# A change to a kernel

A Trainium2 kernel in raw Bass. Each change is traced through the code before it is run; then its result is given, and at the end why.

## The inputs

From the reference program:

~~~python
D_MODEL = 1024
BATCH = 1
SEQ = 256
DEPTH = 2
N_MIXERS = 2
HEAD_DIM = 64
N_Q_HEADS = D_MODEL // HEAD_DIM
N_KV_HEADS = N_Q_HEADS // 4
GQA_GROUP = N_Q_HEADS // N_KV_HEADS
WINDOW = 128
BLOCK = 128
ROT_DIM = HEAD_DIM // 4
ROPE_THETA = 500000.0
LRU_WIDTH = D_MODEL
LRU_BLOCKS = 4
LRU_BLOCK_W = LRU_WIDTH // LRU_BLOCKS
CONV_WIDTH = 4
CONV_LEFT = 2
LRU_C = 8.0
N_EXPERTS = 16
EXPERT_FF = D_MODEL
CAPACITY_FACTOR = 2
LN_EPS = 1e-5
ALPHA = (2 * DEPTH) ** 0.25
BETA = (8 * DEPTH) ** -0.25
N_ATTN_LAYERS = (DEPTH + 1) // 2
N_LRU_LAYERS = DEPTH // 2
GRID_W = 64
CTX_LEN = 256
DEEPNORM_ALPHA = (2 * DEPTH) ** 0.25
DEEPNORM_BETA = (8 * DEPTH) ** -0.25
LN_EPS_2 = 1e-6
N_EVEN = (DEPTH + 1) // 2
N_ODD = DEPTH // 2
GLA_HEADS = 4
GLA_DK = 64
GLA_DV = 128
GLA_QK_W = GLA_HEADS * GLA_DK
GLA_V_W = GLA_HEADS * GLA_DV
GLA_GATE_RANK = 16
GLA_TAU = 16.0
GLA_CHUNK = 64
MLA_HEADS = 8
MLA_NOPE = 64
MLA_ROPE = 32
MLA_V = 64
MLA_Q_RANK = 256
MLA_KV_RANK = 128
Q_BLOCK = 128
def setup_inputs(seed=0):
    out = dict(first_inputs(seed))
    for name, value in second_inputs(seed + 1).items():
        if name != "x":
            out[name + "_2"] = value
    return out
def setup_inputs(seed=0):
    import zlib
    import numpy as np
    out = dict(_drawn_inputs(seed))
    spreads = {}
    factors = {'attn_sink': 8.0,
     'lru_b_rgate': 8.0,
     'lru_b_igate': 8.0,
     'ctx_2': 3.227,
     'ada_b_2': 4.372,
     'gla_b_2': 7.516,
     'gla_norm_g_2': 8.0,
     'mla_q_norm_g_2': 8.0,
     'mla_w_uq_2': 3.756,
     'mla_kv_norm_g_2': 8.0,
     'sgu_b_2': 4.807}
    for name, (base, spread) in spreads.items():
        noise = np.random.default_rng([zlib.crc32(name.encode()), seed]).standard_normal(out[name].shape)
        drawn = base * np.exp(spread * noise) if base else spread * noise
        out[name] = __import__('jax').numpy.asarray(drawn.astype(out[name].dtype))
    for name, factor in factors.items():
        out[name] = (out[name] * factor).astype(out[name].dtype)
    return out
~~~

## The kernel

This version passes the check below. Parts that the changes do not touch are left out, as marked.

~~~python
from contextlib import ExitStack
import numpy as np
import concourse.bass as bass
from concourse import mybir
F32 = mybir.dt.float32
U32 = mybir.dt.uint32
F32R = mybir.dt.float32r
ACT = mybir.ActivationFunctionType
ALU = mybir.AluOpType
AX = mybir.AxisListType
P = 128
D = 1024
S = 256
H = S // P
# ... lines 15 to 20 left out
SLOTS = 7
# ... lines 22 to 31 left out
PACK = P // CAP
# ... lines 33 to 37 left out
GH, GK, GV, GR, GCH = 4, 64, 128, 16, 64
GTAU = 16.0
NCH = S // GCH
# ... lines 41 to 85 left out
    same = (s_ // GCH) == (t_ // GCH)
# ... lines 87 to 89 left out
    row, col = (token // 64).astype(np.float32), (token % 64).astype(np.float32)
# ... lines 91 to 105 left out
    def tell(self, name, *events, by=1):
        self.count[name] = self.count.get(name, 0) + by
        for event in events:
            self.value[event] = (self.sem(name), self.count[name])
        return self.sem(name), by
    def after(self, *event):
        if self.counting:
            return self.value.get(event, (None, 0))
        return self.value[event]
# ... lines 115 to 117 left out
    def then_inc(self, sem, by):
        return self
# ... lines 120 to 124 left out
        self.engine, self.counting, self.passed = engine, counting, {}
# ... lines 126 to 129 left out
    def wait_ge(self, sem, value):
        if self.counting or value <= self.passed.get(id(sem), 0):
            return
        self.passed[id(sem)] = value
        self.engine.wait_ge(sem, value)
# ... lines 135 to 147 left out
        self.copy, self.activation = pick(engine.copy), pick(engine.activation)
# ... lines 149 to 151 left out
class Memory:
    def __init__(self, nc):
        self.nc, self.base, self.at = nc, -(-nc.sbuf_base // 32) * 32, 0
        self.size = (nc.sbuf_top - self.base) // 4
    def place(self, name, at, dims, dt=F32):
        n = int(np.prod(dims))
        assert at + n <= self.size, (name, at + n, self.size)
        handle = self.nc.alloc_sbuf_tensor_at(name, [P, *dims], dt, offset=self.base + 4 * at)
        return handle[tuple(slice(None) for _ in range(len(dims) + 1))]
# ... lines 161 to 169 left out
def units():
    order, occupant, state = [], {}, {"slots": list(range(SLOTS)), "at": 0}
# ... lines 172 to 182 left out
    def expert_units(layer):
        step = 0
# ... lines 185 to 197 left out
        at = state["at"] % SLOTS
# ... lines 199 to 217 left out
    for i, (name, _) in enumerate(EVEN_W):
# ... lines 219 to 227 left out
    for name, _ in ODD_W:
# ... lines 229 to 233 left out
class Program:
    def __init__(self, nc, sig, buf, dram, out, rows_dram, counting):
        self.nc, self.sig, self.B, self.d, self.out, self.rows_dram = nc, sig, buf, dram, out, rows_dram
        sig.counting, sig.count = counting, {}
# ... lines 238 to 257 left out
        at = {n: slot for n, slot, _ in self.B.units}
# ... lines 259 to 263 left out
        sig, a = self.sig, self.a
        raw, hi = self.plain(name), self.B.slot_r[self.B.place_of[f"{name}_hi"]]
        before = self.B.before_of[f"{name}_hi"]
# ... lines 267 to 273 left out
        sig, v = self.sig, self.v
# ... lines 275 to 287 left out
        for _ in range(n):
            self.pe.matmul(bank[:, 0:P], self.B.ident, self.B.ident, start=True, stop=True)
    def turn_x_tensor(self, stage, banks):
        sig, pe, x = self.sig, self.pe, self.B.x
        for half in range(H):
# ... lines 293 to 300 left out
        sig, a = self.sig, self.a
# ... lines 302 to 306 left out
        sig, v = self.sig, self.v
# ... lines 308 to 313 left out
    def out_part_tensor(self, stage, banks, y, y_event, names, free, half, tiles):
        sig, pe = self.sig, self.pe
        w = [self.plain(name).rearrange("p (t c) -> p t c", t=T) for name in names]
        rows = slice(half * P, (half + 1) * P)
# ... lines 318 to 329 left out
        sig, pe = self.sig, self.pe
# ... lines 331 to 339 left out
        sig, a, d = self.sig, self.a, self.d
        _, gain, bias, i = next(s for s in STAGES if s[0] == stage)
# ... lines 342 to 345 left out
        sig, v, B = self.sig, self.v, self.B
# ... lines 347 to 350 left out
        sig, v, B = self.sig, self.v, self.B
        x = B.x[:, half, :]
        one = slice(half, half + 1)
# ... lines 354 to 364 left out
        sig, g, B = self.sig, self.g, self.B
        one = slice(half, half + 1)
# ... lines 367 to 370 left out
        sig, v, x = self.sig, self.v, self.B.x
        for half in range(H):
# ... lines 373 to 380 left out
        sig, sp, d, B = self.sig, self.sp, self.d, self.B
        sp.dma_start(B.ident, d["k_ident"]).then_inc(*sig.tell("ident_loaded", ("ident",), by=16))
        x_rows = d["x"].rearrange("o (h p) d -> p (o h) d", p=P)
        for half in range(H):
            sp.dma_start(B.x[:, half, :], x_rows[:, half, :]).then_inc(*sig.tell(f"x{half}_loaded", ("x", "input", half), by=16))
        for name, slot, before in B.units:
# ... lines 387 to 401 left out
        for half in range(H):
# ... lines 403 to 406 left out
        sig, sp, d, B = self.sig, self.sp, self.d, self.B
# ... lines 408 to 410 left out
    def unit_parts(self, name, slot):
        d = self.d
        tiles = lambda w, c0, c: w.rearrange("(p t) n -> p t n", t=T)[:, :, c0:c0 + c]
# ... lines 414 to 422 left out
        if name.startswith("gu"):
            layer, e, k = (int(i) for i in name[2:].split("_"))
            rows = d["moe_w_gate_up"][layer][e].rearrange("(p t) n -> p t n", t=T)
            return [(slot.rearrange("p (t n) -> p t n", t=2), rows[:, 2 * k:2 * k + 2, :])]
        if name.startswith("down"):
            layer, e, k = (int(i) for i in name[4:].split("_"))
            rows = d["moe_w_down"][layer][e].rearrange("(j c s) n -> c j (s n)", j=PACK, s=2)
# ... lines 430 to 449 left out
    def feature_pair(self, stage, name, w, cols, h, bank, width=P):
        sig, pe = self.sig, self.pe
# ... lines 452 to 458 left out
    def token_half(self, stage, name, w, c, n, h, half, bank):
        sig, pe = self.sig, self.pe
        rows = slice(half * P, (half + 1) * P)
# ... lines 462 to 472 left out
    def attention_tensor(self):
        sig, pe, B, K = self.sig, self.pe, self.B, self.B.bank
# ... lines 475 to 478 left out
        for t in range(T):
            pe.wait_ge(*sig.after("weights", "qkv2", t // 2))
            pe.wait_ge(*sig.after("features", "attention", t // 2))
            for half in range(H):
                rows = slice(half * P, (half + 1) * P)
# ... lines 484 to 506 left out
        for half in range(H):
# ... lines 508 to 512 left out
        vals = B.qkv[:, :, 768 + 512:]
# ... lines 514 to 573 left out
        sig, v, B = self.sig, self.v, self.B
# ... lines 575 to 589 left out
        sig, v, B, K = self.sig, self.v, self.B, self.B.bank
# ... lines 591 to 595 left out
        v.tensor_copy(*self.take_qkv(2, 1)).then_inc(*sig.tell("vector_moved", ("qkv_taken", 2, 1)))
# ... lines 597 to 603 left out
        v.tensor_copy(*self.take_qkv(0, 1)).then_inc(*sig.tell("vector_moved", ("qkv_taken", 0, 1)))
        for c, half in ((2, 0), (2, 1), (0, 0), (0, 1)):
# ... lines 606 to 608 left out
        v.tensor_copy(B.columns, K[6][:, 0:96]).then_inc(*sig.tell("vector_moved", ("columns",)))
        v.wait_ge(*sig.after("qT_turned", 0))
        v.tensor_copy(B.qT[:, 0:2, :].rearrange("p a b -> p (a b)"), K[self.QT_BANKS[0]]).then_inc(*sig.tell("vector_moved", ("qT", 0)))
        v.wait_ge(*sig.after("qkv", 1, 1))
        v.tensor_copy(*self.take_qkv(1, 1)).then_inc(*sig.tell("vector_moved", ("qkv_taken", 1, 1)))
# ... lines 614 to 641 left out
                v.tensor_copy(B.qT[:, 4:6, :].rearrange("p a b -> p (a b)"), K[self.QT_BANKS[2]]).then_inc(*sig.tell("vector_moved", ("qT", 2)))
# ... lines 643 to 645 left out
                v.tensor_copy(B.o[:, i // 2, :], K[self.O_BANKS[i // 2 % 2]][:, 0:S]).then_inc(*sig.tell("vector_moved", ("o", i // 2)))
        self.residual_vector("attention", [K[i] for i in self.OUT_BANKS])
    def attention_scalar(self):
        sig, a, B, K, d = self.sig, self.a, self.B, self.B.bank, self.d
# ... lines 650 to 690 left out
        sig, g, B, d = self.sig, self.g, self.B, self.d
# ... lines 692 to 694 left out
        for dd in range(2):
            g.dma_start(B.w2[dd * GR:(dd + 1) * GR, dd * 256:(dd + 1) * 256], d["gla_w2_2"][0, dd]).then_inc(
                *sig.tell("gate_weights_loaded", ("w2",), by=16))
        for name, key, at in COLUMNS:
# ... lines 699 to 704 left out
        for half in range(H):
            self.norm_pool("attention", half)
    def modulation_tensor(self, layer, c):
        sig, pe, B = self.sig, self.pe, self.B
        w = self.plain(f"ada{layer}{c}").rearrange("p (t c) -> p t c", t=T)
        bank = B.bank[6 + c // 4][:, c % 4 * P:c % 4 * P + P]
# ... lines 711 to 717 left out
        sig, v, B = self.sig, self.v, self.B
# ... lines 719 to 727 left out
        sig, g, B = self.sig, self.g, self.B
# ... lines 729 to 733 left out
    def modulation_store_pool(self, layer):
        sig, g, B = self.sig, self.g, self.B
        g.wait_ge(*sig.after("ada_rows", layer))
        rows = self.rows_dram[layer].rearrange("r (c j n) -> r j c n", j=PACK, n=P)
# ... lines 738 to 745 left out
        sig, v, B = self.sig, self.v, self.B
# ... lines 747 to 758 left out
        sig, pe, B = self.sig, self.pe, self.B
        for _ in range(14):
# ... lines 761 to 788 left out
        for half in range(H):
            tokens(f"v0{half}", "ctx_kv", wk, 256, 256, half)
        yield
        for half in range(H):
# ... lines 793 to 800 left out
        for half in range(H):
# ... lines 802 to 812 left out
        for dd in range(2):
# ... lines 814 to 832 left out
        sig, v, B = self.sig, self.v, self.B
        for _ in range(6):
# ... lines 835 to 839 left out
        for _ in range(6):
            yield
        v.wait_ge(*sig.after("ctx_loaded"))
        for half in range(H):
# ... lines 844 to 852 left out
        for half in range(H):
# ... lines 854 to 887 left out
        for dd in range(2):
# ... lines 889 to 920 left out
        sig, a, B = self.sig, self.a, self.B
        for _ in range(14 + 4):
# ... lines 923 to 945 left out
        for dd in range(2):
# ... lines 947 to 962 left out
        sig, g, B, d = self.sig, self.g, self.B, self.d
        self.modulation_store_pool(0)
        for _ in range(7):
# ... lines 966 to 969 left out
        for _ in range(7):
# ... lines 971 to 973 left out
        for _ in range(4 + 5):
# ... lines 975 to 979 left out
        sig, a = self.sig, self.a
# ... lines 981 to 985 left out
        sig, v = self.sig, self.v
# ... lines 987 to 989 left out
        sig, g = self.sig, self.g
# ... lines 991 to 993 left out
        sig, v = self.sig, self.v
        self.rms_vector(f"{who}_latent", ss, KVR)
        v.wait_ge(*sig.after("root_mean", f"{who}_latent"))
        for half in range(H):
# ... lines 998 to 1000 left out
        sig, pe, B = self.sig, self.pe, self.B
        pe.wait_ge(*sig.after("latents_scaled", who))
        for half in range(H):
# ... lines 1004 to 1012 left out
        pe, B = self.pe, self.B
# ... lines 1014 to 1023 left out
        sig, a = self.sig, self.a
# ... lines 1025 to 1032 left out
        sig, v = self.sig, self.v
# ... lines 1034 to 1038 left out
        sig, pe, B, K = self.sig, self.pe, self.B, self.B.bank
# ... lines 1040 to 1045 left out
        for half in range(H):
            pe.wait_ge(*sig.after("x", BEFORE[stage], half))
        for half in range(H):
# ... lines 1049 to 1055 left out
        for half in range(H):
# ... lines 1057 to 1063 left out
        for half in range(H):
# ... lines 1065 to 1068 left out
        for half in range(H):
# ... lines 1070 to 1085 left out
        for half in range(H):
# ... lines 1087 to 1158 left out
        sig, v, B, K = self.sig, self.v, self.B, self.B.bank
# ... lines 1160 to 1175 left out
        for half in range(H):
# ... lines 1177 to 1183 left out
        for _ in range(CAP // 8):
# ... lines 1185 to 1198 left out
        for half in range(H):
# ... lines 1200 to 1203 left out
        for half in range(H):
# ... lines 1205 to 1210 left out
            v.tensor_copy(B.xs[:, t, :], K[(2, 3, 4, 0, 1)[t % 5]]).then_inc(*sig.tell("vector_moved", ("gathered", stage, t)))
        v.wait_ge(*sig.after("back_turned", stage, 1))
        v.tensor_copy(B.back[:, 2:4, :].rearrange("p a b -> p (a b)"), K[1]).then_inc(*sig.tell("vector_moved", ("back", stage, 1)))
        for half in range(H):
# ... lines 1215 to 1368 left out
    def recurrent_vector(self):
# ... lines 1370 to 1386 left out
        for pair in range(0, T, 2):
            for j in range(CW):
                for f in (pair, pair + 1):
                    tap = B.padded[:, f, j:j + S]
                    if j == 0:
                        v.wait_ge(*sig.after("lru_input", f // 2))
                        v.tensor_scalar(B.xc[:, f, :], tap, self.column("conv_w", f), self.column("conv_b", f), ALU.mult,
                                        ALU.add).then_inc(*sig.tell("convolved", ("conv", f)))
                    else:
                        v.wait_ge(*sig.after("conv", f))
                        v.scalar_tensor_tensor(B.xc[:, f, :], tap, self.column("conv_w", 8 * j + f), B.xc[:, f, :], ALU.mult,
                                               ALU.add).then_inc(*sig.tell("convolved", ("conv", f)))
        def decays(z):
            for f in range(0, T, 2):
# ... lines 1401 to 1405 left out
                v.scalar_tensor_tensor(B.R[z][:, f:f + 2, :], B.two[k], 1.0, B.R[z][:, f:f + 2, :], ALU.add, ALU.mult).then_inc(
                    *sig.tell("grown", ("grown", z)))
        def scans(z):
# ... lines 1409 to 1416 left out
            for f in range(T):
                v.wait_ge(*sig.after("scan_in", z, f))
                v.tensor_tensor_scan(B.R[z][:, f, back], B.a_buf[z][:, f, back], B.I[z][:, f, back], 0.0, ALU.mult, ALU.add).then_inc(
                    *sig.tell("scan_steps", ("scanned", z, f), ("free", "decay_room")))
                if z == 1:
                    v.wait_ge(*sig.after("scanned", 1, f))
                    v.tensor_tensor(B.R[0][:, f, :], B.R[0][:, f, :], B.R[1][:, f, :], ALU.add).then_inc(*sig.tell("lru_outputs"))
# ... lines 1424 to 1434 left out
    def recurrent_scalar(self):
# ... lines 1436 to 1440 left out
        def inputs(unit, first, job):
            for i in (0, 2):
                a.wait_ge(*sig.after("lru", unit, i))
                f, bank = first + i, self.lru_bank(job + i // 2)
                if unit in ("lru2", "lru3"):
                    a.copy(B.padded[:, f:f + 2, 2:S + 2], bank.rearrange("p (a b) -> p a b", a=2)).then_inc(
# ... lines 1447 to 1513 left out
    def modulated_vector(self, stage, banks, slot, hi, lo):
# ... lines 1515 to 1521 left out
        for half in range(H):
            v.wait_ge(*sig.after("flat_mean", stage, half))
            v.tensor_scalar(B.flat_var[:, half:half + 1], B.flat_mv[:, half, 1:2], EPS_SECOND, None, ALU.add).then_inc(
# ... lines 1525 to 1529 left out
        v.wait_ge(*sig.after("modulation", 0 if stage == "even" else 1))
        for pair in (0, 2):
            v.wait_ge(*sig.after("flat_turned", stage, pair))
            for t in (2 * pair, 2 * pair + 1):
                v.tensor_scalar(lo[:, t, :], banks[pair][:, (t % 2) * S:(t % 2 + 1) * S], B.mod[:, slot, 1, t:t + 1],
                                B.mod[:, slot, 0, t:t + 1], ALU.mult, ALU.add).then_inc(*sig.tell("modulated", ("modulated", stage, pair)))
# ... lines 1536 to 1540 left out
    def modulated_scalar(self, stage, banks, slot, hi, lo):
        sig, a, B = self.sig, self.a, self.B
        a.wait_ge(*sig.after("modulation", 0 if stage == "even" else 1))
# ... lines 1544 to 1548 left out
        for pair in range(T // 2):
            both = slice(2 * pair, 2 * pair + 2)
            a.wait_ge(*sig.after("modulated", stage, pair))
            a.copy(hi[:, both, :], lo[:, both, :]).then_inc(*sig.tell("h_rounded", ("h_rounded", stage, pair)))
# ... lines 1553 to 1559 left out
    def gated_residual_vector(self, stage, banks, gate, tmp):
        sig, v, x = self.sig, self.v, self.B.x
        v.wait_ge(*sig.after("gate_row", stage))
        for half in range(H):
            for c in range(2):
# ... lines 1565 to 1570 left out
                v.scalar_tensor_tensor(xs, xs, ALPHA, tmp[c], ALU.mult, ALU.add).then_inc(*sig.tell("summed", ("summed", stage, half, c)))
# ... lines 1572 to 1604 left out
    def even_free(self, job):
# ... lines 1606 to 1608 left out
        elif i >= 2:
            pe.wait_ge(*sig.after("modulated", "even", i - 2))
# ... lines 1611 to 1621 left out
    def even_tensor(self):
# ... lines 1623 to 1628 left out
        def run(job):
# ... lines 1630 to 1633 left out
            if job in ("cq", "ckr", "v"):
                c, n = {"cq": (32, QR), "ckr": (32 + QR, CKR), "v": (0, 512)}[job]
                for half in range(H):
                    self.even_free(f"{job}{half}")
                    last = self.token_half("even", name, w, c, n, h, half, self.even_bank(f"{job}{half}"))
                    last.then_inc(*sig.tell("projected", ("even", f"{job}{half}"), *free))
# ... lines 1640 to 1646 left out
            last.then_inc(*sig.tell("projected", ("even", job), *free))
# ... lines 1648 to 1650 left out
    def even_out(self):
        B = self.B
        return ("even", [B.bank[i] for i in self.EVEN_OUT], B.yT, lambda j: ("gla_y", j) if j < GH else ("mla_y", j - GH),
                ("even_out0", "even_out1"), (("o_gla", 0), ("o_gla", 1), ("gla_y", 1), ("gla_y", 3)))
    def even_take(self, job):
# ... lines 1656 to 1661 left out
        if job in ("v0", "v1"):
            return B.vals[:, int(job[1]), :], bank
        dst = {"q": B.qT_gla, "k": B.kT_gla, "gg0": B.ggT[:, 0:2, :], "gg2": B.ggT[:, 2:4, :], "mg0": B.mgT[:, 0:2, :],
               "mg2": B.mgT[:, 2:4, :]}[job]
        return dst.rearrange("p a b -> p (a b)"), bank
    def even_vector(self):
        sig, v, B, K = self.sig, self.v, self.B, self.B.bank
        self.modulated_vector("even", K, 0, B.h_hi["even"], B.h_raw["even"])
# ... lines 1670 to 1672 left out
        def run(job):
            for j in {"cq": ("cq1",), "ckr": ("ckr1",), "q": ("q",), "v": ("v1",)}.get(job, ()):
                v.wait_ge(*sig.after("even", j))
                if j == "q":
                    v.tensor_scalar(*self.even_take(j), GK ** -0.5, None, ALU.mult).then_inc(*sig.tell("vector_moved", ("even_taken", j)))
                else:
                    v.tensor_copy(*self.even_take(j)).then_inc(*sig.tell("vector_moved", ("even_taken", j)))
        self.even_order("vector", run, self.split_weights_vector, self.linear_vector(), self.latent_vector())
        self.gated_residual_vector("even", [K[i] for i in self.EVEN_OUT], B.even_gate, B.even_tmp)
    def even_scalar(self):
        sig, a, B, K = self.sig, self.a, self.B, self.B.bank
        self.norm_rows_scalar("even")
        for dst, key in ((B.reset, "k_reset"), (B.tri, "k_tri")):
            a.dma_start(dst, self.d[key]).then_inc(*sig.tell("chunk_tables_loaded", ("chunk_tables",), by=16))
        self.modulated_scalar("even", K, 0, B.h_hi["even"], B.h_raw["even"])
# ... lines 1688 to 1690 left out
        def run(job):
            for j in {"lr": ("lr",), "cq": ("cq0",), "ckr": ("ckr0",), "k": ("k",), "v": ("v0",)}.get(job, (job,)):
                if job == "q":
                    continue
                a.wait_ge(*sig.after("even", j))
                if j[0:2] in ("gg", "mg"):
                    a.activation(*self.even_take(j), ACT.Silu).then_inc(*sig.tell("scalar_moved", ("even_taken", j)))
                else:
                    a.copy(*self.even_take(j)).then_inc(*sig.tell("scalar_moved", ("even_taken", j)))
        self.even_order("scalar", run, self.split_weights_scalar, self.linear_scalar(), self.latent_scalar())
    def even_pool(self):
        self.modulated_pool("even")
# ... lines 1703 to 1708 stand in the diff
            self.beside_free(f"gate{i}")
            pe.wait_ge(*sig.after("even_taken", "lr"))
            self.log_gates_tensor(self.beside_bank(f"gate{i}"), i, B.lrT).then_inc(*sig.tell("side_products", ("beside", f"gate{i}")))
        yield
        pe.wait_ge(*sig.after("even_taken", "v1"))
        for job in ("gg0", "gg2", "mg0"):
            pe.wait_ge(*sig.after("even_taken", job))
        for dd in range(2):
            banks = [K[(0, 1, 3, 0)[2 * dd + k]] for k in range(2)]
            pe.wait_ge(*sig.after("decayed", dd))
            if dd:
                pe.wait_ge(*sig.after("att", 0, 0))
            for i in range(2):
                for half in range(H):
                    hs = slice(half * P, (half + 1) * P)
                    for k in range(2):
                        r = slice(64 * k, 64 * k + 64)
                        last = pe.matmul(banks[k][:, (2 * i + half) * P:(2 * i + half + 1) * P], B.ke[dd][r, i, hs], B.qe[dd][r, i, hs],
                                         start=True, stop=True)
                        if i == 1 and half == H - 1:
                            last.then_inc(*sig.tell("mixed", ("att_product", dd, k)))
            yield
            bank = K[(2, 1)[dd]]
            if dd:
                pe.wait_ge(*sig.after("att", 0, 1))
            for half in range(H):
                for i in range(2):
                    o = half * S + i * P
                    last = pe.transpose(bank[:, o:o + P], B.kend[dd][:, i, half * P:(half + 1) * P], B.ident)
            last.then_inc(*sig.tell("mixed", ("kend_turned", dd)))
            yield
        out = (K[2], K[3])
        pe.wait_ge(*sig.after("kendT", 0))
        pe.wait_ge(*sig.after("att", 1, 0))
        pe.wait_ge(*sig.after("even_taken", "v0"))
        pe.wait_ge(*sig.after("even_taken", "v1"))
        started = [False, False]
        for half in range(H):
            for dd in range(2):
                for h in range(GH):
                    pe.wait_ge(*sig.after("att", dd, h % 2))
# ... lines 1750 to 1782 stand in the diff
        pe.wait_ge(*sig.after("o_normed"))
        for half in range(H):
            for pair in range(2):
                for h in (2 * pair, 2 * pair + 1):
                    o = (h % 2) * S + half * P
                    last = pe.transpose(K[pair][:, o:o + P], B.o_gla[:, half, h * GV:(h + 1) * GV], B.ident)
                if half == 1:
                    last.then_inc(*sig.tell("mixed", ("gla_turned", pair)))
# ... lines 1791 to 1796 left out
    def linear_vector(self):
        sig, v, B, K = self.sig, self.v, self.B, self.B.bank
        for i in (0, 2):
            v.wait_ge(*sig.after("beside", f"gate{i}"))
            self.log_gates_bias_vector(self.beside_bank(f"gate{i}"), i, B.z_gla).then_inc(
                *sig.tell("vector_moved", ("beside_taken", f"gate{i}"), ("gates_biased", "even", i)))
        yield
        v.wait_ge(*sig.after("log_terms", "even"))
        v.scalar_tensor_tensor(B.z_gla, B.z_gla, 0.0, B.t_gla, ALU.min, ALU.subtract).then_inc(*sig.tell("log_gates", ("log_gates", "even")))
        yield
        v.wait_ge(*sig.after("chunk_tables"))
        v.wait_ge(*sig.after("log_gates", "even"))
        for dd in range(2):
            for i in range(2):
                back = slice(None) if dd == 0 else slice(None, None, -1)
                v.tensor_tensor_scan(B.bT[:, 2 * dd + i, :][:, back], B.reset[:, dd, :][:, back], B.z_gla[:, 2 * dd + i, :][:, back], 0.0,
                                     ALU.mult, ALU.add).then_inc(*sig.tell("cumulated", ("cumulated",)))
        yield
        v.wait_ge(*sig.after("cumulated"))
        for dd in range(2):
            chunks = lambda ap: ap.rearrange("p i (c t) -> p (i c) t", c=NCH)
            b = chunks(B.bT[:, 2 * dd:2 * dd + 2, :])
            mid = b[:, :, (GCH // 2 - 1 if dd == 0 else GCH // 2)].unsqueeze(2).to_broadcast([P, 2 * NCH, GCH])
            end = b[:, :, (GCH - 1 if dd == 0 else 0)].unsqueeze(2).to_broadcast([P, 2 * NCH, GCH])
            v.tensor_tensor(chunks(B.qe[dd]), b, mid, ALU.subtract).then_inc(*sig.tell("exponents", ("exponents", dd)))
            v.tensor_tensor(chunks(B.kend[dd]), b, end, ALU.subtract).then_inc(*sig.tell("exponents", ("exponents", dd)))
        yield
        for dd in range(2):
            v.wait_ge(*sig.after("decay_exp", dd))
            v.wait_ge(*sig.after("even_taken", "q"))
            v.wait_ge(*sig.after("even_taken", "k"))
            for buf, src in ((B.kend[dd], B.kT_gla), (B.ke[dd], B.kT_gla), (B.qe[dd], B.qT_gla), (B.qb[dd], B.qT_gla)):
                v.tensor_tensor(buf, buf, src, ALU.mult).then_inc(*sig.tell("decayed", ("decayed", dd)))
        yield
# ... lines 1831 to 1837 stand in the diff
                v.wait_ge(*sig.after("att_product", dd, k))
                for i in range(2):
                    for half in range(H):
                        c = (2 * i + half) * P
                        v.copy_predicated(B.att[dd][:, 2 * i + k, half * P:(half + 1) * P], B.tri[:, dd, :], bank[:, c:c + P]).then_inc(
                            *sig.tell("att_masked", ("att", dd, k)))
# ... lines 1844 to 1874 stand in the diff
        by_head = lambda ap: ap.rearrange("p a (h n) -> p (a h) n", h=GH)
        v.wait_ge(*sig.after("gla_squares"))
        v.tensor_reduce(B.gla_ss, by_head(B.gla_junk), AX.X, ALU.add).then_inc(*sig.tell("squares_summed", ("squares", "gla")))
        self.rms_vector("gla", B.gla_ss, GV)
        yield
        v.wait_ge(*sig.after("root_mean", "gla"))
        v.wait_ge(*sig.after("o_gla", 0))
        v.wait_ge(*sig.after("o_gla", 1))
        v.tensor_tensor(by_head(B.o_gla), by_head(B.o_gla), B.gla_r.unsqueeze(2).to_broadcast([P, H * GH, GV]), ALU.mult).then_inc(
# ... lines 1884 to 1892 left out
    def linear_scalar(self):
        sig, a, B, K = self.sig, self.a, self.B, self.B.bank
        for i in (0, 2):
            a.wait_ge(*sig.after("gates_biased", "even", i))
# ... lines 1897 to 1900 left out
        a.activation(B.t_gla, B.t_gla, ACT.Ln, bias=1.0).then_inc(*sig.tell("log_terms", ("log_terms", "even")))
        yield
        yield
        for dd in range(2):
            last = B.bT[:, 2 * dd:2 * dd + 2, :].rearrange("p i (c t) -> p (i c) t", c=NCH)[:, :, (GCH - 1 if dd == 0 else 0)]
# ... lines 1906 to 1908 left out
            a.activation(B.qe[dd], B.qe[dd], ACT.Exp, scale=1.0 / GTAU).then_inc(*sig.tell("decay_exp"))
            a.activation(B.kend[dd], B.kend[dd], ACT.Exp, scale=-1.0 / GTAU).then_inc(*sig.tell("decay_exp"))
            a.activation(B.qb[dd], B.bT[:, 2 * dd:2 * dd + 2, :], ACT.Exp, scale=1.0 / GTAU).then_inc(*sig.tell("decay_exp"))
            a.activation(B.end[:, dd, :], last, ACT.Exp, scale=1.0 / GTAU).then_inc(*sig.tell("decay_exp", ("decay_exp", dd)))
            yield
        for dd in range(2):
            yield
# ... lines 1916 to 1922 stand in the diff
        for half in range(H):
            a.wait_ge(*sig.after("o_gla", half))
            a.activation(B.gla_junk[:, half, :], B.o_gla[:, half, :], ACT.Square).then_inc(*sig.tell("gla_squares", ("gla_squares",)))
        for _ in range(4):
            yield
        a.wait_ge(*sig.after("gla_turned", 1))
        a.wait_ge(*sig.after("ada_stored", 0))
# ... lines 1930 to 1941 stand in the diff
        sig, pe, B, K = self.sig, self.pe, self.B, self.B.bank
        yield
        self.beside_free("lat")
        self.turned_latents_tensor(self.beside_bank("lat"), B.ckr, "even").then_inc(*sig.tell("side_products", ("beside", "lat")))
        yield
        self.beside_free("cqT")
# ... lines 1948 to 1976 left out
        for job in ("mg2", "v0"):
# ... lines 1978 to 1981 left out
        for j in range(MH // 2):
            for kind in range(2):
# ... lines 1984 to 1996 left out
                last.then_inc(*sig.tell("mixed", ("latent", n)))
# ... lines 1998 to 2034 left out
    def latent_vector(self):
# ... lines 2036 to 2058 left out
        v.tensor_copy(B.qr[:, 1, :], self.beside_bank("qr1")[:, 0:MH * MR]).then_inc(*sig.tell("vector_moved", ("beside_taken", "qr1")))
# ... lines 2060 to 2070 left out
        for j in range(MH // 2):
# ... lines 2072 to 2077 left out
            v.tensor_copy(B.kT_lat[MN:MQ, n + 1, :], B.krT).then_inc(*sig.tell("vector_moved", ("heads_lat", n + 1, 2)))
            yield
        for kt in (1, 3):
            n = MH + kt
            v.wait_ge(*sig.after("latent", n))
            v.tensor_copy(B.vals_lat[:, kt, :], K[4 + n % 4]).then_inc(*sig.tell("vector_moved", ("latent_taken", n)))
        yield
        for n in range(NB + 4):
# ... lines 2086 to 2098 left out
            if n >= 6 and n % 4 == 2:
                j = n // 4 - 1
                v.wait_ge(*sig.after("values_lat", j))
                v.wait_ge(*sig.after("even_taken", "mg0" if j < 2 else "mg2"))
# ... lines 2103 to 2105 left out
    def latent_scalar(self):
# ... lines 2107 to 2117 left out
        a.copy(B.qr[:, 0, :], self.beside_bank("qr0")[:, 0:MH * MR]).then_inc(*sig.tell("scalar_moved", ("beside_taken", "qr0")))
        yield
        yield
        for b in range(2):
            a.wait_ge(*sig.after("beside", f"qrT{b}"))
            for i in (1, 3):
                a.copy(B.qT_lat[MN:MQ, 4 * b + i, :], self.beside_bank(f"qrT{b}")[MR * i:MR * (i + 1), 0:S]).then_inc(
# ... lines 2125 to 2127 left out
        for j in range(MH // 2):
            n = 2 * j + 1
            a.wait_ge(*sig.after("latent", n))
            for i in range(2):
                a.copy(B.kT_lat[0:MN, 2 * j + i, :], K[4 + n % 4][64 * i:64 * i + 64, :]).then_inc(
                    *sig.tell("scalar_moved", ("latent_taken", n), ("heads_lat", 2 * j + i, 1)))
            a.wait_ge(*sig.after("latT"))
            a.copy(B.kT_lat[MN:MQ, 2 * j, :], B.krT).then_inc(*sig.tell("scalar_moved", ("heads_lat", 2 * j, 2)))
            yield
        for kt in (0, 2):
            n = MH + kt
            a.wait_ge(*sig.after("latent", n))
            a.copy(B.vals_lat[:, kt, :], K[4 + n % 4]).then_inc(*sig.tell("scalar_moved", ("latent_taken", n)))
        yield
        for n in range(NB + 4):
# ... lines 2143 to 2148 left out
            if 2 <= n < NB + 2:
# ... lines 2150 to 2154 left out
                a.copy(B.pT_lat[h % 4][:, :, half * P:(half + 1) * P], self.latent_bank("t", i).rearrange("p (a b) -> p a b", a=KT)).then_inc(
# ... lines 2156 to 2161 left out
    def rotate_vector(self, heads, n, tmp, ready0, ready1, name, event):
# ... lines 2163 to 2166 left out
        for half in range(H):
# ... lines 2168 to 2176 left out
            v.tensor_tensor(b, tmp[2], tmp[3], ALU.add).then_inc(*sig.tell(name, event(half)))
            v.wait_ge(*sig.now(name))
    def odd_tensor(self):
# ... lines 2180 to 2203 left out
        last.then_inc(*sig.tell("mixed", ("sgu_turned",)))
        for n in range(2 * NG):
# ... lines 2206 to 2210 left out
            if n % 2 == 0:
# ... lines 2212 to 2214 left out
                last.then_inc(*sig.tell("mixed", ("fc_product", g)))
            else:
# ... lines 2217 to 2220 left out
                last.then_inc(*sig.tell("mixed", ("fr_product", g)))
        pe.wait_ge(*sig.after("sguT"))
        pe.wait_ge(*sig.after("v_normed"))
        for g in range(NG):
# ... lines 2225 to 2229 left out
            last.then_inc(*sig.tell("mixed", ("sgu_product", g)))
# ... lines 2231 to 2233 left out
    def odd_vector(self):
# ... lines 2235 to 2239 left out
        v.tensor_copy(B.fT[:, 2:4, :].rearrange("p a b -> p (a b)"), K[5]).then_inc(*sig.tell("vector_moved", ("odd_taken", 1)))
# ... lines 2241 to 2244 left out
        v.tensor_copy(B.sguT.rearrange("p a b -> p (a b)"), K[6]).then_inc(*sig.tell("vector_moved", ("sguT",)))
# ... lines 2246 to 2254 left out
        v.tensor_scalar(B.v_var, B.v_mv[:, :, 1], 1.0, EPS_SECOND, ALU.mult, ALU.add).then_inc(*sig.tell("v_variance", ("v_variance",)))
# ... lines 2256 to 2268 left out
        for g in range(NG):
            y = B.yT_odd[:, NG + g, :]
            v.wait_ge(*sig.after("sgu_product", g))
            v.tensor_tensor(y.rearrange("p (h t) -> p h t", h=H), K[(7 + 2 * NG + g) % 8][:, 0:S].rearrange("p (h t) -> p h t", h=H),
                            B.sgu_b[:, g * P:(g + 1) * P].unsqueeze(1).to_broadcast([P, H, P]), ALU.add).then_inc(*sig.tell("sgu_steps"))
# ... lines 2274 to 2280 left out
    def odd_scalar(self):
# ... lines 2282 to 2294 left out
        a.copy(flat(B.fT[:, 0:2, :]), K[4]).then_inc(*sig.tell("scalar_moved", ("odd_taken", 0)))
# ... lines 2296 to 2310 left out
        for g in range(0, NG, 2):
            a.wait_ge(*sig.after("fc_product", g))
            a.copy(B.fc[:, :, g * 2 * P:(g + 1) * 2 * P], K[(7 + 2 * g) % 8].rearrange("p (a b) -> p a b", a=H)).then_inc(
# ... lines 2314 to 2358 left out
def buffers(nc, ctx):
# ... lines 2360 to 2400 left out
    B.back = M.place("back", xT_at, [NE // PACK, S])
# ... lines 2402 to 2406 left out
    B.place, B.gated = M.take("place", H, NE), M.take("gated", H, NE * CAP)
# ... lines 2408 to 2411 left out
    B.ada_rows = M.place("ada_rows", M.at, [NA, P])
# ... lines 2413 to 2423 left out
    B.ctx_kT, B.ctx_vals, B.ctx_lrT = M.take("ctx_kT", 2, S), M.take("ctx_vals", H, GH * GV), M.take("ctx_lrT", S)
# ... lines 2425 to 2432 left out
    B.I = [M.take("i0", T, S), M.place("i1", padded_at, [T, S])]
# ... lines 2434 to 2442 left out
    B.qT_gla, B.kT_gla = M.take("gla_qT", 2, S), M.take("gla_kT", 2, S)
    B.even_tmp = [M.place(f"even_tmp{i}", at + 512 * i, [512]) for i in range(2)]
    at = M.at
    B.vals, B.even_gate = M.take("gla_values", H, GH * GV), M.place("gate0", at, [D])
    B.ggT, B.lrT = M.take("ggT", GH, S), M.take("lrT", S)
    h_at = M.at
# ... lines 2449 to 2455 stand in the diff
    B.flat_rstd, B.flat_var, B.flat = M.take("flat_rstd", H), M.take("flat_var", H), M.take("flat", H, D)
    M.at = flat_at
    B.bT = M.take("bT", 4, S)
    top = M.at
    B.z_gla, B.t_gla = M.take("gla_z", 4, S), M.take("gla_t", 4, S)
    M.at = top
    B.end = M.take("decay_end", 2, 8)
    B.ke, B.qe, B.kend, B.qb = ([M.take(f"{n}{dd}", 2, S) for dd in range(2)] for n in ("ke", "qe", "kend", "qb"))
    B.o_gla, B.gla_junk = M.take("gla_out", H, GH * GV), M.place("gla_squares", flat_at, [H, GH * GV])
# ... lines 2465 to 2476 left out
    B.pT_lat += [M.place(f"mla_pT{2 + dd}", h_at + 2048 + 1024 * dd, [KT, S]) for dd in range(2)]
# ... lines 2478 to 2486 left out
    B.fc = M.place("fc", fc_at, [H, 2 * NG * P])
# ... lines 2488 to 2493 left out
def build(nc, dram, out):
    with ExitStack() as ctx:
        rows_dram = [nc.dram_tensor(f"ada_rows{i}", [2, 3 * D], F32, kind="Internal").ap() for i in range(DEPTH)]
        sig, buf = Signals(nc, ctx), buffers(nc, ctx)
        for counting in (True, False):
            Program(nc, sig, buf, dram, out, rows_dram, counting).build()
# ... lines 2500 to 2516 left out
~~~

## The check

Each version is built for the chip and then run in the instruction-level simulator with its race detector on. The run must end, and the outputs must be finite and agree with the reference within bounds. A version can fail by a data race, a semaphore race, a deadlock, NaN or inf, wrong values, a read of memory that it has not written, or a refusal by the build. The simulator fills memory that was never written with NaN and refuses most reads of bytes that still belong to an earlier tile. The race detector takes semaphore waits and drains, with what follows from them, as order. Queue order serves between TensorE's matmuls and transposes, except in the row-tile case below; on another engine it does not order a compute instruction's write after an earlier compute instruction's read, whatever the distance. It also counts as data races, when nothing orders them, two engines on one PSUM bank and 32-partition quadrant, reads included; two matmuls from different row tiles of one tiling mode into one bank and quadrant; and two Pool instructions in which different Q7 cores both read or both write the same 16 partitions, the cores being counted from each operand's start partition. A wait on an engine's compute instruction covers its earlier compute instructions. Most reads of SBUF or PSUM bytes last written under another tensor's name are refused, padding included.

## Change 1, to the kernel above

~~~diff
--- before.py
+++ after.py
@@ -1703,6 +1703,8 @@
         self.even_order("pool", None, None, self.linear_pool(), self.latent_pool())
         for half in range(H):
             self.norm_pool("even", half)
+    def state(self, dd, step):
+        return self.B.state[dd][step % 2] if step else self.B.state0[:, dd]
     def linear_tensor(self):
         sig, pe, B, K = self.sig, self.pe, self.B, self.B.bank
         for i in (0, 2):
@@ -1750,33 +1752,55 @@
                     pe.matmul(out[half][:, h * GV:(h + 1) * GV], B.att[dd][:, h, half * P:(half + 1) * P],
                               B.vals[:, half, h * GV:(h + 1) * GV], start=not started[half], stop=False, skip_group_check=True)
                     started[half] = True
-            yield
-        for step in range(NCH):
-            chunks = (step, NCH - 1 - step)
+            if half == 0:
+                yield
+        def chunk(dd, step):
+            return step if dd == 0 else NCH - 1 - step
+        def products(step):
+            for i in range(2):
+                for kk in range(2):
+                    for dd in range(2):
+                        c = chunk(dd, step)
+                        rows, at = slice(64 * (c % 2), 64 * (c % 2) + 64), c // 2 * S + i * P + 64 * kk
+                        last = pe.matmul(K[c % 2][64 * kk:64 * kk + 64, step % 2 * S + i * P:step % 2 * S + (i + 1) * P],
+                                         B.kend[dd].rearrange("p a b -> p (a b)")[rows, at:at + 64],
+                                         B.vals[rows, c // 2, (2 * i + kk) * GV:(2 * i + kk + 1) * GV], start=True, stop=True)
+                        if (i, kk) == (1, 1):
+                            last.then_inc(*sig.tell("mixed", ("state_product", dd, step)))
+        def reads(step, kk):
             for dd in range(2):
-                pe.wait_ge(*sig.after("state", dd, step))
+                pe.wait_ge(*(sig.after("state", dd, step) if step else sig.after("states")))
+            r = slice(64 * kk, 64 * kk + 64)
             for i in range(2):
-                for dd, c in enumerate(chunks):
-                    rows = slice(64 * (c % 2), 64 * (c % 2) + 64)
-                    last = pe.matmul(out[c // 2][rows, i * 256:(i + 1) * 256], B.qb[dd][:, i, c * GCH:(c + 1) * GCH],
-                                     B.state[dd][step % 2][:, i, :], start=False, stop=(step == NCH - 1), skip_group_check=True)
+                for dd in range(2):
+                    c = chunk(dd, step)
+                    last = pe.matmul(out[c // 2][64 * (c % 2):64 * (c % 2) + 64, (2 * i + kk) * GV:(2 * i + kk + 1) * GV],
+                                     B.qb[dd][r, i, c * GCH:(c + 1) * GCH], self.state(dd, step)[r, i, :], start=False,
+                                     stop=(step == NCH - 1), skip_group_check=True)
                     if i == 1:
-                        last.then_inc(*sig.tell("mixed", ("state_read", dd, step)))
-            if step == NCH - 1:
-                break
-            if step == 0:
-                pe.wait_ge(*sig.after("att", 1, 1))
-                pe.wait_ge(*sig.after("kendT", 1))
-            for i in range(2):
-                for dd, c in enumerate(chunks):
-                    rows, half = slice(64 * (c % 2), 64 * (c % 2) + 64), c // 2
-                    last = pe.matmul(K[dd][:, i * 256:(i + 1) * 256],
-                                     B.kend[dd].rearrange("p a b -> p (a b)")[rows, half * S + i * P:half * S + (i + 1) * P],
-                                     B.vals[rows, half, i * 256:(i + 1) * 256], start=True, stop=True)
-                    if i == 1:
-                        last.then_inc(*sig.tell("mixed", ("state_product", dd, step)))
-            yield
-        for _ in range(3):
+                        last.then_inc(*sig.tell("mixed", ("state_read", dd, step, kk), ("state_read", dd, step)))
+        pe.wait_ge(*sig.after("att", 1, 1))
+        pe.wait_ge(*sig.after("kendT", 1))
+        products(0)
+        products(1)
+        yield
+        reads(0, 0)
+        yield
+        reads(0, 1)
+        reads(1, 1)
+        for dd in range(2):
+            pe.wait_ge(*sig.after("state", dd, 2))
+        products(2)
+        yield
+        reads(1, 0)
+        reads(2, 0)
+        yield
+        reads(2, 1)
+        reads(3, 1)
+        yield
+        reads(3, 0)
+        yield
+        for _ in range(2):
             yield
         pe.wait_ge(*sig.after("state", 0, NCH - 1))
         pe.wait_ge(*sig.after("state", 1, NCH - 1))
@@ -1831,7 +1855,6 @@
         v.wait_ge(*sig.after("even", "mg2"))
         for dd in range(2):
             v.memset(B.att[dd], 0.0).then_inc(*sig.tell("zeroed", ("zeroed", dd)))
-        for dd in range(2):
             v.wait_ge(*sig.after("zeroed", dd))
             for k in range(2):
                 bank = K[(0, 1, 3, 0)[2 * dd + k]]
@@ -1844,31 +1867,26 @@
             yield
             if dd == 0:
                 yield
+        yield
+        yield
         v.wait_ge(*sig.after("states"))
-        v.wait_ge(*sig.after("states_zeroed"))
-        for dd in range(2):
-            for k in range(2):
-                r = slice(64 * k, 64 * k + 64)
-                v.tensor_copy(B.state[dd][0][r, :, k * GV:(k + 1) * GV], B.state0[r, dd, :, :]).then_inc(
-                    *sig.tell("states_moved", ("state", dd, 0)))
-        for _ in range(3):
-            yield
         for step in range(NCH - 1):
             for dd in range(2):
                 c = step if dd == 0 else NCH - 1 - step
-                cur, nxt = B.state[dd][step % 2], B.state[dd][(step + 1) % 2]
-                v.wait_ge(*sig.after("state_product", dd, step))
-                v.wait_ge(*sig.after("state", dd, step))
+                cur, nxt = self.state(dd, step), self.state(dd, step + 1)
+                v.wait_ge(*sig.after("state_product", dd, max(step, 1)))
                 if step:
-                    v.wait_ge(*sig.after("state_read", dd, step - 1))
+                    v.wait_ge(*sig.after("state", dd, step))
+                if step >= 2:
+                    v.wait_ge(*sig.after("state_read", dd, step - 1, 1))
+                    v.wait_ge(*sig.after("state_read", dd, step - 1, 0))
                 for i in range(2):
-                    for kk in range(2):
-                        r = slice(64 * kk, 64 * kk + 64)
-                        v.scalar_tensor_tensor(nxt[r, i, kk * GV:(kk + 1) * GV], cur[r, i, kk * GV:(kk + 1) * GV],
-                                               B.end[r, dd, i * NCH + c:i * NCH + c + 1],
-                                               K[dd][r, i * 256 + kk * GV:i * 256 + (kk + 1) * GV], ALU.mult, ALU.add).then_inc(
-                            *sig.tell("states_moved", ("state", dd, step + 1)))
-            yield
+                    v.scalar_tensor_tensor(nxt[:, i, :], cur[:, i, :], B.end[:, dd, i * NCH + c:i * NCH + c + 1],
+                                           K[c % 2][:, step % 2 * S + i * P:step % 2 * S + (i + 1) * P], ALU.mult, ALU.add).then_inc(
+                        *sig.tell("states_moved", ("state", dd, step + 1)))
+            yield
+        yield
+        yield
         v.wait_ge(*sig.after("state_read", 1, NCH - 1))
         v.tensor_copy(B.o_gla[:, 1, :], K[3]).then_inc(*sig.tell("vector_moved", ("o_gla", 1)))
         yield
@@ -1916,7 +1934,7 @@
             a.wait_ge(*sig.after("kend_turned", dd))
             a.copy(B.kend[dd].rearrange("p a b -> p (a b)"), K[(2, 1)[dd]]).then_inc(*sig.tell("scalar_moved", ("kendT", dd)))
             yield
-        for _ in range(5):
+        for _ in range(6):
             yield
         a.wait_ge(*sig.after("state_read", 1, NCH - 1))
         a.copy(B.o_gla[:, 0, :], K[2]).then_inc(*sig.tell("scalar_moved", ("o_gla", 0)))
@@ -1930,12 +1948,6 @@
         a.dma_start(B.even_gate, self.rows_dram[0][0, 2 * D:3 * D].partition_broadcast(P)).then_inc(
             *sig.tell("gate0_row_loaded", ("gate_row", "even"), by=16))
     def linear_pool(self):
-        sig, g, B = self.sig, self.g, self.B
-        yield
-        g.wait_ge(*sig.after("even", "mg2"))
-        for dd in range(2):
-            for i in range(2):
-                g.memset(B.state[dd][i], 0.0).then_inc(*sig.tell("states_zeroed", ("states_zeroed",)))
         yield
         self.rms_pool("gla", self.B.gla_ss, self.B.gla_r)
     def latent_tensor(self):
@@ -2449,7 +2461,7 @@
     B.h_hi, B.h_raw, B.h_lo = {}, {}, {}
     _, B.h_hi["even"] = M.take_both("even_h_hi", T, S)
     B.h_raw["even"], B.h_lo["even"] = M.take_both("even_h", T, S)
-    B.state = [[M.place(f"state{dd}{i}", h_at + 512 * (2 * dd + i), [2, 2 * GV]) for i in range(2)] for dd in range(2)]
+    B.state = [[M.place(f"state{dd}{i}", h_at + 256 * (2 * dd + i), [2, GV]) for i in range(2)] for dd in range(2)]
     B.att = [M.place(f"att{dd}", h_at + 2048 + 1024 * dd, [4, 2 * P]) for dd in range(2)]
     flat_at = M.at
     B.flat_stats, B.flat_mv = M.take("flat_stats", H, 12), M.take("flat_mv", H, 2)
~~~

### Trace

1. Hunks in order.
- `state(dd, step)`: step 0 is `B.state0[:, dd]`, later steps `B.state[dd][step % 2]`.
- `linear_tensor`: new `products` (into `K[c % 2]`, column halves by `step % 2`) and `reads` (64-row operands, into `out` = K[2], K[3]), new order, new events `("state_read", dd, step, kk)`.
- `linear_vector`: the memset of `att[dd]` merges into the mask loop.
- `linear_vector`: state copies and the `states_zeroed` wait go; the update covers 128 partitions; waits change.
- `linear_scalar`: 6 yields for 5.
- `linear_pool`: state memsets go, one yield fewer.
- `buffers`: `B.state` becomes [2, 128] at `h_at + 256 * n`.

2. Values of `products`. `kend[dd]` after the turn holds tokens on partitions, columns `half * S + i * P`, with head 2i+kk at `64 * kk`. So `at = c // 2 * S + i * P + 64 * kk` picks head 2i+kk, and `vals` columns `(2 * i + kk) * GV` match. The output lands at partitions 64kk, columns `step % 2 * 256 + i * 128`, at most 512. Chunks: step 0 gives c = 0, 3; step 1 gives 1, 2; step 2 gives 2, 1. The vector reads `K[c % 2]` at the same columns with the same c. Each matmul is `start=True, stop=True`, so cleared bits cost nothing. The indices agree.

3. Do `products` mix row tiles in one bank? Rows are `64 * (c % 2)` and the bank is `K[c % 2]`: K[0] always gets row tile 0, K[1] row tile 64, at all three steps. Queue order serves inside each. Earlier users: K[0] is read for `("att", 1, 0)`'s neighbour; the mask banks are (0, 1, 3, 0), so K[0] is last read by `("att", 1, 1)` and K[1] by the scalar copy `("kendT", 1)`. Both are waited on before `products(0)`. Closed.

4. Vector reads of K[0], K[1] against PE writes. Step 0 waits `("state_product", dd, max(step, 1))`. Per step the last two matmuls are dd=0 then dd=1, each with an increment. Vector step 0, dd=0 reads K[0] (c=0) after `("state_product", 0, 1)`. The matmul that follows that one is step 1, dd=1, i=1, kk=1: c = 3 − 1 = 2, bank `K[0]`, partitions 64..127, columns 384..512.

5. Is that matmul ordered with the read? The vector lines are `v.wait_ge(*sig.after("state_product", dd, max(step, 1)))` and then `scalar_tensor_tensor(..., K[c % 2][:, step % 2 * S + i * P: ...])`. For dd=0, step 0 the only other preceding wait in the block is `("states")`. If `mixed` stands at n after `products(0)`, then `("state_product", 0, 1)` is n+1 and `("state_product", 1, 1)` is n+2. The vector waits for n+1 only, and reads K[0] columns 0..128 and 128..256 on all 128 partitions. The matmul carrying n+2 writes K[0] quadrants 2 and 3. A wait covers earlier instructions of the engine, not later ones. PE for its part waits on nothing from the vector between the two matmuls: both sit inside one `products(1)` call.

6. Could an earlier vector wait close it indirectly? The mask loop waits `("att_product", 1, 1)`, which precedes `products(0)` on PE. The two bare `yield`s hand over to `even_order`, which interleaves `latent_vector`; its waits on `("latent", n)` also count on `mixed`. The yields are aligned by slot: on PE slot by slot, dd loop 4 slots, half 0 one slot, then half 1 with `products(0)`, `products(1)`. On the vector, counting from the same point (gates, log gates, scans, exponents, decayed are the earlier slots; PE has fewer), the interleave depends on `even_order`, which is left out. Whether a latent wait on a larger `mixed` value stands before vector step 0 cannot be read from the printed lines. On the printed lines of `linear_vector`, nothing orders the pair. Different columns do not help: the Trainium skill, PSUM — Partial Sum Buffer, states that a TensorE write and a VectorE read on one bank and quadrant collide even at disjoint columns. This is a bank conflict on K[0].

7. The other vector reads. Step 0, dd=1 reads K[1] after n+2, which covers all of `products(1)`. Step 1 follows in queue order under the same waits. `products(2)` waits `("state", dd, 2)` for both dd, the last vector instruction of step 1, covering all reads of steps 0 and 1. Step 2: dd=0 has c=2, K[0]; the matmul after `("state_product", 0, 2)` is dd=1, c=1, K[1], so no overlap; dd=1 waits its own last matmul. Within one step the banks differ by dd; only the cross-step wait at step 0 swaps them, as step 4 showed.

8. Row tiles in `reads`. The output `out[c // 2]` at partitions `64 * (c % 2)` is written with row tile `64 * kk`. Quadrant pairs by step: step 0 K[2] low, K[3] high; step 1 K[2] high, K[3] low; step 2 K[3] low, K[2] high; step 3 K[3] high, K[2] low. So steps 0 and 3 share places, as do 1 and 2.
- `reads(0, 0)` then `reads(0, 1)`: row tiles 0 and 64 into the same bank and quadrants, with only a `yield` between; `reads(0, 1)` repeats the `("states")` wait, which is dropped as passed. What the yield inserts is left out. By the printed lines this is a second candidate for a race.
- `reads(1, 1)` to `reads(1, 0)`: the wait `("state", dd, 2)` lies between, but vector step 1 waits no `state_read`, since the condition is `step >= 2`. Again only that wait, `products(2)` and a yield separate them.
- `reads(2, 0)` to `reads(2, 1)`, `reads(3, 1)` to `reads(3, 0)`: the same pattern. Latent matmuls in the gap may carry waits; those lines are not printed.

9. State buffers. Vector step 0 writes `state[dd][1]`, step 1 writes `state[dd][0]`, step 2 rewrites `state[dd][1]` after `("state_read", dd, 1, 1)` and `(..., 1, 0)`; its own earlier read at step 1 is covered by `("state", dd, 2)`. All 128 partitions are written before the first read, so the removed memsets are not needed. The removed Pool wait `("even", "mg2")` is matched by the vector's own wait at the head of the mask block. `state0` is read on both engines after `("states")`.

10. Deadlock. Vector step 2 needs `products(2)` and `reads(1, 0)`; these need `("state", dd, 2)`, from vector step 1, which needs only `products(1)`. `reads(3, 1)` needs vector step 2, which needs only earlier PE work. No cycle inside the linear path. The final wait `("state_read", 1, 3)` takes the last telling, `reads(3, 0)`, dd=1, i=1, the last matmul into `out`. The merged memset of `att[1]` is followed by its own `("zeroed", 1)` wait.

11. Weighing. Indices, legality and first writes hold. The first unordered pair is the vector's step 0, dd=0 read of K[0] against the last matmul of `products(1)` into K[0], waited one increment short. The row-tile alternations in `reads` are of the same class and come later. Only an unprinted latent wait could close them. The forecast is a data race on PSUM bank K[0].

Verdict before the run: it fails with a data race (chance of passing: 30 in 100).

### Result

The version failed with a data race.

~~~text
PsumBankConflict: PSUM bank conflict (core 0): PE WRITE(bank2) and the earlier PE WRITE(bank2) both use PSUM bank 2, partitions 0-31, and nothing orders them: the earlier instruction is PE instruction #4337 and engine PE is only synchronized with PE instructions through #4307. PSUM collision: two Tensor Engine matmuls from different row tiles (stationary operands at SBUF partitions 0 and 64, tiling mode 64x64) write the same PSUM bank quadrant (partitions 0-63 and 0-63) without ordering. The PE array runs different row tiles of one tiling mode concurrently; on trn2 this is NRT error 1004 (PSUM_COLLISION) at 4 or more fp32 columns per matmul and silently wrong sums at 1-2 columns.
Prior Instruction I-5751 :  PE Matmult out=[dt.float32@bank2_set+256:[[512, 64], [1, 128]]] in=[dt.float32@context_states_62_set+128:[[512, 64], [1, 128]], dt.float32@qb0_212_set+256:[[512, 64], [1, 64]]] start_tensor_calc=False stop_tensor_calc=False tile_size=(64, 64) tile_position=(0, 0)  update:S[mixed]++1
Current Instruction I-5755 :  PE Matmult out=[dt.float32@bank2_set+128:[[512, 64], [1, 128]]] in=[dt.float32@context_states_62_set+32768:[[512, 64], [1, 128]], dt.float32@qb0_212_set+32768:[[512, 64], [1, 64]]] start_tensor_calc=False stop_tensor_calc=False tile_size=(64, 64) tile_position=(64, 0) 
~~~

## Trying a fix

Step 8 found it: prior I-5751 is `reads(0, 0)`, dd=0, i=1 (bank2+256, position (0, 0)); current I-5755 is `reads(0, 1)`, dd=0, i=0 (bank2+128, position (64, 0)). Each second row tile needs a wait; the short wait of steps 4 and 5 is mended too.

~~~diff
--- before.py
+++ after.py
@@ -1771,4 +1771,6 @@
             for dd in range(2):
                 pe.wait_ge(*(sig.after("state", dd, step) if step else sig.after("states")))
+            if kk != step % 2:
+                pe.wait_ge(*sig.after("state_read", 1, step, step % 2))
             r = slice(64 * kk, 64 * kk + 64)
             for i in range(2):
@@ -1875,5 +1877,5 @@
                 c = step if dd == 0 else NCH - 1 - step
                 cur, nxt = self.state(dd, step), self.state(dd, step + 1)
-                v.wait_ge(*sig.after("state_product", dd, max(step, 1)))
+                v.wait_ge(*sig.after("state_product", 1, max(step, 1)))
                 if step:
                     v.wait_ge(*sig.after("state", dd, step))
~~~

Steps 0 and 2 read kk=0 first, steps 1 and 3 kk=1 first, so the new wait precedes every change of row tile in a shared quadrant. It names the dd=1 event, told last. The vector now waits for all of `products(1)`. Neither wait looks ahead of its work, so no cycle arises here. The left-out `even_order` and the shortened `linear_pool` keep some risk of a hidden fault. Chance of passing: 73 in 100.

The patched version passed the check.

The run passes with a wait at all four row-tile changes; the failing run reported only the first of them, and the patched version was not run on a chip. Each second `reads` now waits for the first; the four call sites could hold the waits instead. The vector hunk was not tested alone: whether left-out lines already ordered the K[0] pair is not shown, and at step 2, dd=0 its wait is longer than K[0] needs.

## Why change 1 failed

Different row tiles of one tiling mode may not write one bank and quadrant unordered, disjoint columns included; the Trainium skill, PSUM — Partial Sum Buffer, says so. At 128 columns a chip would raise error 1004 if the matmuls overlap (not run). Before the change, each state read took all 128 rows of a zero-padded state, so the state reads had no separate row tiles.

The trace in hindsight. The outcome was reached by a wrong cause. Step 8 named the reported pair, "`reads(0, 0)` then `reads(0, 1)`", but ranked it second. Step 11's "The first unordered pair is the vector's step 0, dd=0 read of K[0]" is not borne out: the check stopped at a pair of PE writes in K[2]. Step 6's "This is a bank conflict on K[0]" rested on left-out `even_order` lines, and no run reported it. The failing run settles step 8's doubt: what stands at that `yield` does not order the pair. Neither run shows whether the other three alternations were unordered: the first stopped at the first pair, the second ran with all four waits, and what stands at their `yield`s is left out.

To carry over. When a 128-row matmul is split into 64-row operands, list for each piece its row tile against its output bank and quadrant. Two row tiles of one tiling mode on one bank and quadrant need an order from semaphore waits or a drain, or must be moved off the shared bank and quadrant; queue order and disjoint columns do not serve.
